# A change to a kernel

A Trainium2 kernel in Tile for eight cores. Each change is traced through the code before it is run; then its result is given, and at the end why.

## The inputs

From the reference program:

~~~python
D_MODEL = 1024
BATCH = 1
SEQ = 2048
DEPTH = 1
CONV_CH = D_MODEL // 2
CONV_K = 31
CONV_GROUPS = 8
POOL_CH = D_MODEL // 2
POOL_WINDOWS = (2, 4, 8, 16)
N_POOL_GROUPS = len(POOL_WINDOWS)
POOL_GROUP_CH = POOL_CH // N_POOL_GROUPS
POOL_GROUP_OUT = D_MODEL // N_POOL_GROUPS
N_BRANCH = 2
COL_A_VAL = CONV_CH
COL_A_GATE = 2 * CONV_CH
COL_POOL = 2 * CONV_CH + POOL_CH
COL_GATE_A = COL_POOL + D_MODEL
IN_COLS = COL_POOL + N_BRANCH * D_MODEL
D_FF = ((8 * D_MODEL // 3 + 127) // 128) * 128
FFN_K = 3
ALPHA = (2.0 * DEPTH) ** 0.25
BETA = (8.0 * DEPTH) ** -0.25
LN_EPS = 1e-5
N_MOD = 6
kernel_name = "hybrid_conformer_pool_deepnorm_adaln_block"
_drawn_inputs = setup_float32
def setup_float32(seed: int = 0) -> dict:
    key = jax.random.key(0)
    ks = jax.random.split(key, 24)
    f32 = jnp.float32
    L = DEPTH
    def nrm(k, shape, scale):
        return jax.random.normal(k, shape, f32) * scale
    def gain(k, shape):
        return 1.0 + 0.05 * jax.random.normal(k, shape, f32)
    return {
        "x": jax.random.normal(ks[0], (BATCH, SEQ, D_MODEL), f32),
        "c": jax.random.normal(ks[1], (BATCH, D_MODEL), f32),
        "w_ada": nrm(ks[2], (L, D_MODEL, N_MOD * D_MODEL), 0.5 * D_MODEL ** -0.5),
        "b_ada": nrm(ks[3], (L, N_MOD * D_MODEL), 0.02),
        "w_in": nrm(ks[4], (L, D_MODEL, IN_COLS), D_MODEL ** -0.5),
        "w_dw_a": nrm(ks[5], (L, CONV_K, CONV_CH), CONV_K ** -0.5),
        "b_dw_a": nrm(ks[6], (L, CONV_CH), 0.02),
        "ln_a_g": gain(ks[7], (L, CONV_CH)),
        "ln_a_b": nrm(ks[8], (L, CONV_CH), 0.02),
        "w_pw_a": nrm(ks[9], (L, CONV_CH, D_MODEL), BETA * CONV_CH ** -0.5),
        "w_pool": nrm(ks[10], (L, N_POOL_GROUPS, POOL_GROUP_CH, POOL_GROUP_OUT), BETA * POOL_GROUP_CH ** -0.5),
        "pool_scale": gain(ks[11], (L, D_MODEL)),
        "w_out": nrm(ks[12], (L, D_MODEL, D_MODEL), BETA * D_MODEL ** -0.5),
        "ln1_g": gain(ks[13], (L, D_MODEL)),
        "ln1_b": nrm(ks[14], (L, D_MODEL), 0.02),
        "w_up": nrm(ks[15], (L, D_MODEL, 2 * D_FF), BETA * D_MODEL ** -0.5),
        "w_dw_f": nrm(ks[16], (L, FFN_K, 2 * D_FF), FFN_K ** -0.5),
        "b_dw_f": nrm(ks[17], (L, 2 * D_FF), 0.02),
        "w_down": nrm(ks[18], (L, D_FF, D_MODEL), BETA * D_FF ** -0.5),
        "ln2_g": gain(ks[19], (L, D_MODEL)),
        "ln2_b": nrm(ks[20], (L, D_MODEL), 0.02),
    }
def setup_float32(seed=0):
    import zlib
    import numpy as np
    out = dict(_drawn_inputs(seed))
    spreads = {}
    factors = {'b_ada': 8.0,
     'b_dw_a': 8.0,
     'ln_a_g': 33.883,
     'ln_a_b': 64.0,
     'pool_scale': 24.919,
     'ln1_b': 2.865,
     'b_dw_f': 28.287,
     'ln2_b': 2.95}
    for name, (base, spread) in spreads.items():
        noise = np.random.default_rng([zlib.crc32(name.encode()), seed]).standard_normal(out[name].shape)
        drawn = base * np.exp(spread * noise) if base else spread * noise
        out[name] = __import__('jax').numpy.asarray(drawn.astype(out[name].dtype))
    for name, factor in factors.items():
        out[name] = (out[name] * factor).astype(out[name].dtype)
    return out
def setup_inputs():
    return {k: jnp.asarray(v).astype(jnp.bfloat16) for k, v in setup_float32(0).items()}
~~~

## The kernel

This version passes the check below. Lines that stand in the diff are not repeated here, as marked.

~~~python
# ... lines 1 to 5 stand in the diff
BF = mybir.dt.bfloat16
F32 = mybir.dt.float32
AF = mybir.ActivationFunctionType
OP = mybir.AluOpType
ALPHA = 2.0 ** 0.25
EPS = 1e-5
NT = 256
HALO = 32
T = NT + HALO
# ... lines 15 to 20 stand in the diff
    bf = ml_dtypes.bfloat16
    ident = np.eye(128, dtype=np.float32)
    i4 = np.zeros((128, 32), np.float32)
    for p in range(128):
        i4[p, p % 32] = 1
    esel = np.zeros((128, 32), np.float32)
    for s in range(4):
        for q in range(8):
            j = 30 - 4 * q - s
            if j >= 0:
                esel[j, s * 8 + q] = 0.5
    shared = np.concatenate([ident, i4, esel], axis=1).astype(bf)
    g = np.zeros((128, 256), np.float32)
    for p in range(128):
        for m in range(128):
# ... lines 36 to 42 stand in the diff
        if r > 0:
            for j in range(2):
                per[r, 2 * (r - 1) + j, 1 + j] = 1.0
        for gi, w in enumerate((2, 4, 8, 16)):
            for t in range(16):
                per[r, :, 3 + gi * 16 + t] = w / min(t + 1, w) if r == 0 else 1.0
    return shared, per, fid
def kernel(tc, ins, outs):
    nc = tc.nc
    out = outs[0]
    shared_np, per_np, fid_np = consts()
    shared_d = nc.inline_tensor(shared_np, name="c_shared")
    per_d = nc.inline_tensor(per_np, name="c_per")
    fid_d = nc.inline_tensor(fid_np, name="c_fid")
    x = ins["x"]
    SYNC = mybir.DependencyInfo(mybir.DependencyClass.Sync, mybir.DependencyReason.DATA)
    def after(later, earlier):
        tc.add_manual_dep(later.ins, earlier.ins.name, SYNC, reason="queue depth")
    with tc.sbuf_pool(name="w", bufs=10) as wp, tc.sbuf_pool(name="k", bufs=1) as kp, \
            tc.sbuf_pool(name="d", bufs=2) as dp, tc.sbuf_pool(name="b", bufs=2) as bp, \
            tc.psum_pool(name="ps", bufs=8) as pp, tc.manual_schedule():
        def bank(shape, dt=F32, name="bank"):
            return pp.tile(shape, dt, tag="bank", name=name)
        c_sb = kp.tile([128, 8], BF, name="c_sb")
        nc.scalar.dma_start(out=c_sb[:], in_=ins["c"][0, :].rearrange("(p j) -> p j", j=8))
        csh = kp.tile([128, 192], BF, name="csh")
        nc.scalar.dma_start(out=csh[:], in_=shared_d[:, :])
        nc.scalar.preload_act_table_set("gelu_apprx_tanh_and_others")
        pid = nc.sync.partition_id()
        xt = kp.tile([128, 3, D], BF, name="xt")
        nc.sync.dma_start(out=xt[:, 0, :], in_=x[0, bass.ds(pid * 256, 128), :])
        wa1 = kp.tile([128, 8, 256], BF, name="wa1")
        nc.sync.dma_start(out=wa1[:], in_=ins["w_ada"][0, :, bass.ds(pid * 256, 256)].rearrange("(p j) n -> p j n", j=8))
        ba = kp.tile([128, 6], BF, name="ba")
        nc.sync.dma_start(out=ba[:, 0:2], in_=ins["b_ada"][0, bass.ds(pid * 256, 256)].rearrange("(p b) -> p b", b=2))
        nc.sync.dma_start(out=xt[:, 1, :], in_=x[0, bass.ds(pid * 256 + 128, 128), :])
        nc.sync.dma_start(out=xt[0:32, 2, :], in_=x[0, bass.ds((pid + 7) % 8 * 256 + 224, 32), :])
        wdw = kp.tile([31, 512], BF, name="wdw")
        nc.sync.dma_start(out=wdw[:], in_=ins["w_dw_a"][0])
        nc.sync.dma_start(out=ba[:, 2:6], in_=ins["b_ada"][0, bass.ds(2048 + pid * 512, 512)].rearrange("(p b) -> p b", b=4))
        ident = csh[:, 0:128]
        i4 = csh[:, 128:160]
        esel = csh[:, 160:192]
        mhalf = kp.tile([128, 4], F32, name="mhalf")
        nc.vector.memset(mhalf[:], -0.5)
        ones_b = kp.tile([128, 1], BF, name="ones_b")
        nc.vector.memset(ones_b[:], 1.0)
        th_c = kp.tile([128, 8], F32, name="th_c")
        nc.scalar.activation(th_c[:], c_sb[:], AF.Tanh, scale=0.5)
        sc_f = kp.tile([128, 8], F32, name="sc_f")
        nc.vector.scalar_tensor_tensor(sc_f[:], th_c[:], 1.0, c_sb[:], OP.add, OP.mult)
        sc = kp.tile([128, 8], BF, name="sc")
        nc.vector.tensor_scalar(sc[:], sc_f[:], 0.5, None, OP.mult)
        def stats(src, n, st, mv):
            for h in range(2):
                nc.vector.bn_stats(st[0:n, h, :], src[h])
            nc.vector.bn_aggr(mv, st[0:n].rearrange("p h f -> p (h f)"))
        st = kp.tile([128, 3, 2, 6], F32, name="st")
        mv = kp.tile([128, 3, 2], F32, name="mv")
        rs = kp.tile([128, 4], F32, name="rs")
        ve = kp.tile([128, 4], F32, name="ve")
        xh = kp.tile([128, 3, D], BF, name="xh", tag="xh")
        def xstats(i):
            n = 128 if i < 2 else 32
            stats([xt[0:n, i, 0:512], xt[0:n, i, 512:1024]], n, st[:, i], mv[0:n, i, :])
            nc.vector.tensor_scalar(ve[0:n, i:i + 1], mv[0:n, i, 1:2], EPS, None, OP.add)
        def xpow(i):
            n = 128 if i < 2 else 32
            nc.gpsimd.tensor_tensor(rs[0:n, i:i + 1], ve[0:n, i:i + 1], mhalf[0:n, 0:1], OP.pow)
        def xnorm(i):
            n = 128 if i < 2 else 32
            nc.vector.tensor_scalar(xh[0:n, i, :], xt[0:n, i, :], mv[0:n, i, 0:1], rs[0:n, i:i + 1], OP.subtract, OP.mult)
        def matvec(wa, nb, boff, name):
            ps = bank([128, nb], name=f"ps_{name}")
            wv_ = wa.rearrange("p j (m b) -> p j b m", b=nb)
            for b in range(nb):
                for j in range(8):
                    nc.tensor.matmul(ps[:, b:b + 1], wv_[:, j, b, :], sc[:, j:j + 1], start=j == 0, stop=j == 7)
            mine = kp.tile([128, nb], F32, name=f"mine_{name}")
            last = nc.vector.tensor_tensor(mine[:], ps[:], ba[:, boff:boff + nb], OP.add)
            return mine, last
        def gather(mine, nb, name):
            every = kp.tile([128, 8, nb], F32, name=f"every_{name}")
            with tc.collective(replica_groups=GROUPS, shared_outs=[every[:]], sems=1) as cc:
# ... lines 127 to 132 stand in the diff
        ev1 = gather(mine1, 2, "m1")
        xnorm(0)
        queue = []
        def stream(out_, in_, gate=None, depth=3):
            d = nc.sync.dma_start(out=out_, in_=in_)
            if gate is not None:
                after(d, gate)
            if len(queue) >= depth:
                after(d, queue[-depth])
            queue.append(d)
        def wpiece(name):
            return wp.tile([128, 4096], BF, tag="w", name=name)
        w_in = ins["w_in"][0].rearrange("(r p b) n -> p r b n", p=128, b=2)
        def kview(t, nk, n):
            return t.rearrange("p (k n) -> p k n", k=nk, n=n)
        wvg = []
        for i in range(2):
            t = wpiece(f"wvg{i}")
            tv = t[:].rearrange("p (h r b n) -> p h r b n", h=2, r=4, b=2)
            for h in range(2):
                for b in range(2):
                    stream(tv[:, h, :, b], w_in[:, :, b, 512 * h + 256 * i:512 * h + 256 * i + 256],
                           gate=mine1_done if not queue else None, depth=5)
            wvg.append(t[:].rearrange("p (h k n) -> p h k n", h=2, k=8))
        wa2 = wpiece("wa2")
        stream(wa2[:].rearrange("p (k n) -> p k n", k=8),
               ins["w_ada"][0, :, bass.ds(2048 + pid * 512, 512)].rearrange("(p j) n -> p j n", j=8), depth=2)
        cper = kp.tile([128, 67], F32, name="cper")
        nc.sync.dma_start(out=cper[:], in_=per_d[bass.ds(pid, 1), :, :].rearrange("o p f -> (o p) f"))
        mask = cper[:, 0:1]
        wcol = {}
        for i, name in enumerate(("wp", "ga0", "ga1", "gb0", "gb1")):
            t = wpiece(name)
            c0 = 1024 + 512 * i
            for b in range(2):
                stream(t[:].rearrange("p (r b n) -> p r b n", r=4, b=2)[:, :, b], w_in[:, :, b, c0:c0 + 512], depth=4)
            wcol[name] = t[:].rearrange("p (k n) -> p k n", k=8)
            if i == 0:
                va = kp.tile([12, 128], BF, name="va")
                for q, n in enumerate(("b_dw_a", "ln_a_g", "ln_a_b")):
                    nc.sync.dma_start(out=va[4 * q:4 * q + 4, :], in_=ins[n][0].rearrange("(k p) -> k p", p=128))
        rows = {}
        def row(n):
            rows[n] = kp.tile([128, D], BF, name=f"row_{n}")
            nc.sync.dma_start(out=rows[n][:], in_=ins[n][0:1, :].partition_broadcast(128))
# ... lines 178 to 229 stand in the diff
                nc.tensor.matmul(psw[32 * s:32 * s + 32, g, :], wdw[:, 32 * g:32 * g + 32], esel[0:31, 8 * s:8 * s + 8],
                                 start=True, stop=True, tile_position=(0, 32 * s), skip_group_check=True)
        wv = kp.tile([128, 16, 8], BF, name="wv")
        nc.scalar.copy(wv[:], psw[:])
        wd_t = bp.tile([128, 4096], BF, tag="big", name="wd")
        wd = wd_t[:].rearrange("p (g q c) -> p g q c", g=16, q=8)
        nc.gpsimd.tensor_tensor(wd.rearrange("p g q c -> p (g q) c"),
                                i4.unsqueeze(1).broadcast_to([128, 128, 32]),
                                wv[:].rearrange("p g q -> p (g q)").unsqueeze(2).broadcast_to([128, 128, 32]), OP.mult)
        hT = kp.tile([128, 8, T], BF, name="hT", tag="hT")
        xv = xh[:].rearrange("p i (r c b) -> p i r b c", r=4, b=2)
        pxs = []
        for k2 in range(4):
# ... lines 243 to 255 stand in the diff
        def proj(w, t0, n, ps):
            for k in range(8):
                nc.tensor.matmul(ps, w[:, k, :], hT[:, k, t0:t0 + n], start=k == 0, stop=k == 7)
        ya = kp.tile([128, 4, T], BF, name="ya")
        for c in range(4):
            w = wvg[c // 2]
            c0 = (c % 2) * 128
            pg = bank([128, T], name="pg")
            proj(w[:, 1, :, c0:c0 + 128], 0, T, pg[:])
            pv = bank([128, T], name="pv")
            proj(w[:, 0, :, c0:c0 + 128], 0, T, pv[:])
            tg = dp.tile([128, T], BF, name="tg")
            nc.scalar.activation(tg[:], pg[:], AF.Tanh, scale=0.5)
            nc.vector.scalar_tensor_tensor(ya[:, c, :], tg[:], 1.0, pv[:], OP.add, OP.mult)
        mine2, _ = matvec(wa2[:].rearrange("p (k n) -> p k n", k=8), 4, 2, "m2")
        ev2 = gather(mine2, 4, "m2")
        nc.vector.tensor_scalar(ya[:, :, 0:HALO], ya[:, :, 0:HALO], mask, None, OP.mult)
        R = kp.tile([128, 4, 4, T], BF, name="R", tag="f")
# ... lines 274 to 282 stand in the diff
            proj(wcol["wp"][:, :, 128 * c:128 * c + 128], 0, T, pu[:])
            nc.scalar.copy(u[:, c, :], pu[:])
        nc.gpsimd.tensor_tensor(u[:, :, 0:HALO], u[:, :, 0:HALO],
                                mask.unsqueeze(2).broadcast_to([128, 4, HALO]), OP.mult)
        cur = u
        for lev in range(4):
            sh = 1 << lev
            lo = (2 << lev) - 1
            nxt = sA if lev % 2 == 0 else sB
            nc.gpsimd.tensor_tensor(nxt[:, lev:4, lo:T], cur[:, lev:4, lo:T], cur[:, lev:4, lo - sh:T - sh], OP.add)
# ... lines 293 to 305 stand in the diff
        vaT = kp.tile([128, 12], F32, name="vaT")
        nc.scalar.copy(vaT[:], psv[:])
        hga = kp.tile([128, 8], F32, name="hga")
        nc.vector.tensor_scalar(hga[:], vaT[:, 4:12], 0.5, None, OP.mult)
        y = kp.tile([128, 2, 4, NT], BF, name="y", tag="y")
        for k in range(4):
            ps = bank([128, NT], name="pconv")
            for q in range(8):
                for g in range(4):
                    nc.tensor.matmul(ps[32 * g:32 * g + 32, :], wd[:, 4 * k + g, q, :],
                                     R[:, k, g, HALO - 4 * q:HALO - 4 * q + NT], start=q == 0, stop=q == 7,
                                     tile_position=(0, 32 * g), skip_group_check=True)
            nc.scalar.activation(y[:, 0, k, :], ps[:], AF.Identity, bias=vaT[:, k:k + 1])
            nc.scalar.activation(y[:, 1, k, :], ps[:], AF.Square, bias=vaT[:, k:k + 1])
        pl = kp.tile([128, 4, NT], BF, name="pl")
        for g in range(4):
# ... lines 322 to 328 stand in the diff
        sc2p = kp.tile([128, 8], F32, name="sc2p")
        nc.vector.tensor_scalar(sc2p[:], ev2[:, 16:24], 1.0, None, OP.add)
# ... lines 331 to 347 stand in the diff
                for k in range(4):
                    nc.tensor.matmul(pst[:, i, j:j + 1], y[:, j, k, 128 * i:128 * i + 128], ones_b[:], start=k == 0, stop=k == 3)
        sst = kp.tile([128, 2, 2], F32, name="sst")
        nc.vector.tensor_scalar(sst[:], pst[:], 1.0 / 512, None, OP.mult)
        m2t = kp.tile([128, 2], F32, name="m2t")
        nc.vector.tensor_tensor(m2t[:], sst[:, :, 0], sst[:, :, 0], OP.mult)
# ... lines 354 to 387 stand in the diff
            ts = slice(128 * i, 128 * i + 128)
            for m in range(0, 8, 2):
                pb = bank([128, 2, 128], name="pb")
                pa = bank([128, 2, 128], name="pa")
                for mm in range(2):
                    nc.tensor.matmul(pb[:, mm, :], wpl[:, m // 2, mm * 128:mm * 128 + 128], pl[:, m // 2, ts], start=True, stop=True)
                for mm in range(2):
                    for k in range(4):
                        nc.tensor.matmul(pa[:, mm, :], wpwv[:, k, 128 * (m + mm):128 * (m + mm) + 128], ya2[:, k, ts], start=k == 0, stop=k == 3)
                mb = dp.tile([128, 2, 128], BF, name="mb")
                nc.vector.scalar_tensor_tensor(mb[:], tab[:, 1, m:m + 2, ts], 1.0, pb[:], OP.add, OP.mult)
                ma = dp.tile([128, 2, 128], BF, name="ma")
                nc.vector.scalar_tensor_tensor(ma[:], tab[:, 0, m:m + 2, ts], 1.0, pa[:], OP.add, OP.mult)
                nc.vector.tensor_tensor(mg[:, m:m + 2, ts], ma[:], mb[:], OP.add)
        x1 = kp.tile([128, 2, D], BF, name="x1")
        xh2 = kp.tile([128, 2, D], BF, name="xh2", tag="xh")
        h2 = kp.tile([128, 8, NT + 2], BF, name="h2")
        x2v = xh2[:].rearrange("p i (r c b) -> p i r b c", r=2, b=4)
        def outproj(i):
            pm = []
            for h in range(2):
                ps = bank([128, 512], name="pm")
                nc.tensor.matmul(ps[:], ident, xt[:, i, 512 * h:512 * h + 512], start=True, stop=False)
                for k in range(8):
                    nc.tensor.matmul(ps[:], mg[:, k, 128 * i:128 * i + 128],
                                     wo[k // 4][:, (k % 4) * 1024 + 512 * h:(k % 4) * 1024 + 512 * h + 512],
                                     start=False, stop=k == 7)
                pm.append(ps)
            return pm
        def midln(i, pm):
            s_ = dp.tile([128, 2, 2, 6], F32, name="ms")
            a_ = dp.tile([128, 2, 4], F32, name="ma_")
            stats([p[:] for p in pm], 128, s_[:, 0], a_[:, 0, 0:2])
            nc.vector.tensor_scalar(a_[:, 0, 2:3], a_[:, 0, 1:2], EPS / ALPHA ** 2, None, OP.add)
            nc.gpsimd.tensor_tensor(a_[:, 0, 3:4], a_[:, 0, 2:3], mhalf[:, 0:1], OP.pow)
            lt = [dp.tile([128, 512], F32, name="lt", tag="lt") for h in range(2)]
            for h in range(2):
                sl = slice(512 * h, 512 * h + 512)
                nc.vector.scalar_tensor_tensor(lt[h][:], pm[h][:], a_[:, 0, 0:1], rows["ln1_g"][:, sl], OP.subtract, OP.mult)
            for h in range(2):
                sl = slice(512 * h, 512 * h + 512)
                nc.vector.scalar_tensor_tensor(x1[:, i, sl], lt[h][:], a_[:, 0, 3:4], rows["ln1_b"][:, sl], OP.mult, OP.add)
                nc.vector.bn_stats(s_[:, 1, h, :], x1[:, i, sl])
            nc.vector.bn_aggr(a_[:, 1, 0:2], s_[:, 1].rearrange("p h f -> p (h f)"))
            nc.vector.tensor_scalar(a_[:, 1, 2:3], a_[:, 1, 1:2], EPS, None, OP.add)
            nc.gpsimd.tensor_tensor(a_[:, 1, 3:4], a_[:, 1, 2:3], mhalf[:, 0:1], OP.pow)
            for h in range(2):
# ... lines 435 to 456 stand in the diff
        pm0 = outproj(0)
        f = kp.tile([128, NFF, NT], BF, name="f", tag="f")
# ... lines 459 to 465 stand in the diff
            nc.tensor.transpose(psf[:, j, :], vf[:, j, :], ident[0:44, 0:44])
# ... lines 467 to 477 stand in the diff
        ph = bank([128, 8, 2], name="ph")
        halv = hal[:].rearrange("q (r c b) -> q r b c", r=2, b=4)
        for k in range(8):
            nc.tensor.matmul(ph[:, k, :], halv[:, k // 4, k % 4, :], selb[:], start=True, stop=True)
# ... lines 482 to 511 stand in the diff
            v = upchunk(j, 0)
            gl = dp.tile([128, NT], BF, name="gl")
            nc.scalar.activation(gl[:], g[:], AF.Gelu_apprx_tanh)
# ... lines 515 to 521 stand in the diff
                nc.tensor.matmul(ps[64 * h:64 * h + 64, :], ident[:, m0:m0 + 64], x1[:, i, 512 * h:512 * h + 512],
                                 start=True, stop=False, tile_position=(0, 64 * h), skip_group_check=True)
            for j in range(NFF):
                for h in range(2):
# ... lines 526 to 540 stand in the diff
            nc.gpsimd.tensor_tensor(a_[:, 7:8], a_[:, 6:7], mhalf[:, 0:1], OP.pow)
            t = dp.tile([128, 512], F32, name="lt", tag="lt")
# ... lines 543 to 558 stand in the diff
~~~

## The check

Each version is built for the chip and then run in the instruction-level simulator with its race detector on. The run must end, and the outputs must be finite and agree with the reference within bounds. A version can fail by a data race, a semaphore race, a deadlock, NaN or inf, wrong values, a read of memory that it has not written, or a refusal by the build. The simulator fills memory that was never written with NaN and refuses most reads of bytes that still belong to an earlier tile. Tile gives a tile its slot at its first write; tiles of one tag take their slots in the order in which the code first writes them, while other ready work may be reordered; a deadlock over slots is found when the kernel is built.

## Change 1, to the kernel above

~~~diff
--- before.py
+++ after.py
@@ -1,5 +1,7 @@
 import numpy as np
 import ml_dtypes
+from concourse.libnrt import ArmIdentity
+from concourse.kernels.custom_comms.operand import get_peer_info
 import concourse.bass as bass
 import concourse.tile as tile
 from concourse import mybir
@@ -15,6 +17,7 @@
 NFF = 22
 D = 1024
 GROUPS = [list(range(8))]
+BY_LOGICAL = {ArmIdentity(k, n=128).logical: ArmIdentity(k, n=128).pa for k in range(128)}
 def input_shard_spec():
     return {}
 def consts():
@@ -36,7 +39,7 @@
             if p % 64 == m % 64:
                 g[p, m] = 0.5
                 g[p, 128 + m] = 0.5 if p < 64 else -0.5
-    fid = np.concatenate([ident, g], axis=1)
+    fid = g
     per = np.zeros((8, 128, 1 + 2 + 64), np.float32)
     for r in range(8):
         per[r, :, 0] = 0.0 if r == 0 else 1.0
@@ -127,6 +130,11 @@
                 inc = cc.remote_dma_broadcast_einops(every[:], mine[:], remote_sem=cc.sems[0], repeat="R p f -> S p R f")
                 cc.wait_inc(cc.sems[0], inc, acquire=[every[:]])
             return every[:].rearrange("p r b -> p (r b)")
+        def warm(n):
+            ps = bank([128, 512], name="warm")
+            for _ in range(n):
+                nc.tensor.matmul(ps[:], ident, xt[:, 0, 0:512], start=True, stop=True)
+        warm(4)
         xstats(0)
         xpow(0)
         mine1, mine1_done = matvec(wa1[:], 2, 0, "m1")
@@ -178,52 +186,64 @@
         wpool = kp.tile([128, 4, 256], BF, name="wpool")
         nc.sync.dma_start(out=wpool[:], in_=ins["w_pool"][0].rearrange("g c d -> c g d"))
         row("pool_scale")
-        wpw = wpiece("wpw")
-        stream(wpw[:].rearrange("p (k n) -> p k n", k=4), ins["w_pw_a"][0].rearrange("(k p) n -> p k n", p=128), depth=2)
         wo = []
-        for i in range(2):
+        def load_wo(i):
             t = wpiece(f"wo{i}")
             stream(t[:].rearrange("p (k n) -> p k n", k=4),
                    ins["w_out"][0, 512 * i:512 * i + 512, :].rearrange("(k p) n -> p k n", p=128), depth=2)
             wo.append(t)
+        load_wo(0)
+        wpw = wpiece("wpw")
+        stream(wpw[:].rearrange("p (k n) -> p k n", k=4), ins["w_pw_a"][0].rearrange("(k p) n -> p k n", p=128), depth=2)
+        load_wo(1)
         row("ln1_g")
         row("ln1_b")
         vf = kp.tile([44, 4, 128], BF, name="vf")
         for j in range(3):
             nc.sync.dma_start(out=vf[:, j, :], in_=ins["w_dw_f"][0, j].rearrange("(k p) -> k p", p=128))
         nc.sync.dma_start(out=vf[:, 3, :], in_=ins["b_dw_f"][0].rearrange("(k p) -> k p", p=128))
-        fid = kp.tile([128, 384], F32, name="fid")
-        nc.sync.dma_start(out=fid[:], in_=fid_d[:, :])
-        ident_f = fid[:, 0:128]
-        wup = []
+        wup, wdn = [], []
         w_up = ins["w_up"][0].rearrange("(r p b) n -> p r b n", p=128, b=4)
-        for i in range(11):
+        def load_up(i):
             t = wpiece(f"wup{i}")
             tv = t[:].rearrange("p (h r b n) -> p h r b n", h=2, r=2, b=4)
             for h in range(2):
                 for r in range(2):
                     stream(tv[:, h, r], w_up[:, r, :, 2816 * h + 256 * i:2816 * h + 256 * i + 256], depth=7)
             wup.append(t[:].rearrange("p (h k n) -> p h k n", h=2, k=8))
-            if i == 1:
-                row2 = {}
-                for n in ("ln2_g", "ln2_b"):
-                    row2[n] = kp.tile([128, 512], BF, name=f"row_{n}")
-                    for h in range(2):
-                        nc.sync.dma_start(out=row2[n][64 * h:64 * h + 64, :],
-                                          in_=ins[n][0:1, 512 * h:512 * h + 512].partition_broadcast(64))
-        wdn = []
-        for i in range(6):
+        def load_down(i):
             t = wpiece(f"wdn{i}")
             nk = 4 if i < 5 else 2
             stream(t[:, 0:nk * 1024].rearrange("p (k n) -> p k n", k=nk),
-                   ins["w_down"][0, 512 * i:512 * i + 128 * nk, :].rearrange("(k p) n -> p k n", p=128), depth=2)
+                   ins["w_down"][0, 512 * i:512 * i + 128 * nk, :].rearrange("(k p) n -> p k n", p=128), depth=3)
             wdn.append(t)
+        load_up(0)
+        load_up(1)
+        load_down(0)
+        fid = kp.tile([128, 256], F32, name="fid")
+        nc.sync.dma_start(out=fid[:], in_=fid_d[:, :])
+        row2 = {}
+        for n in ("ln2_g", "ln2_b"):
+            row2[n] = kp.tile([128, 512], BF, name=f"row_{n}")
+            for h in range(2):
+                nc.sync.dma_start(out=row2[n][64 * h:64 * h + 64, :],
+                                  in_=ins[n][0:1, 512 * h:512 * h + 512].partition_broadcast(64))
+        load_up(2)
+        for i in range(1, 6):
+            load_down(i)
+            load_up(i + 2)
+        for i in range(8, 11):
+            load_up(i)
+        hs = kp.tile([32, 4], F32, name="hs")
+        nc.scalar.activation(xh[0:32, 2, :], xt[0:32, 2, :], AF.Identity, accum_out=hs[:, 0:1])
         xstats(1)
         xpow(1)
-        xstats(2)
+        nc.vector.tensor_scalar(hs[:, 1:2], hs[:, 0:1], -1.0 / D, None, OP.mult)
+        nc.scalar.activation(xh[0:32, 2, :], xt[0:32, 2, :], AF.Square, bias=hs[:, 1:2], accum_out=hs[:, 2:3])
+        xnorm(1)
+        nc.vector.tensor_scalar(ve[0:32, 2:3], hs[:, 2:3], 1.0 / D, EPS, OP.mult, OP.add)
         xpow(2)
-        xnorm(1)
-        xnorm(2)
+        nc.vector.tensor_scalar(xh[0:32, 2, :], xt[0:32, 2, :], hs[:, 1:2], rs[0:32, 2:3], OP.add, OP.mult)
         psw = bank([128, 16, 8], name="psw")
         for s in range(4):
             for g in range(16):
@@ -243,13 +263,15 @@
             ps = bank([128, 2, T], BF, name="ps_xT")
             pxs.append(ps)
         for i, n, o in ((0, 128, 32), (1, 128, 160), (2, 32, 0)):
+            if i == 1:
+                warm(4)
             for k in range(8):
                 nc.tensor.transpose(pxs[k // 2][:, k % 2, o:o + n], xv[0:n, i, k // 2, k % 2, :], ident[0:n, 0:n])
         sc1p = kp.tile([128, 8], F32, name="sc1p")
         nc.vector.tensor_scalar(sc1p[:], ev1[:, 8:16], 1.0, None, OP.add)
         for k in range(8):
             src = pxs[k // 2][:, k % 2, :]
-            if k % 2 == 0:
+            if k in (0, 2, 4, 5, 7):
                 nc.vector.tensor_scalar(hT[:, k, :], src, sc1p[:, k:k + 1], ev1[:, k:k + 1], OP.mult, OP.add)
             else:
                 nc.scalar.activation(hT[:, k, :], src, AF.Identity, bias=ev1[:, k:k + 1], scale=sc1p[:, k:k + 1])
@@ -274,9 +296,9 @@
         for s in range(4):
             for g in range(4):
                 nc.vector.tensor_copy(R[32 * s:32 * s + 32, :, g, s:T], ya[32 * g:32 * g + 32, :, 0:T - s])
-        u_t = kp.tile([128, 4, T], F32, name="u")
-        sA_t = kp.tile([128, 4, T], F32, name="sA")
-        sB_t = kp.tile([128, 4, T], F32, name="sB")
+        u_t = kp.tile([128, 4, T], F32, name="u", tag="t_u")
+        sA_t = kp.tile([128, 4, T], F32, name="sA", tag="t_sA")
+        sB_t = kp.tile([128, 4, T], F32, name="sB", tag="t_sB")
         u, sA, sB = u_t[:], sA_t[:], sB_t[:]
         for c in range(4):
             pu = bank([128, T], name="pu")
@@ -293,13 +315,15 @@
             cur = nxt
         tab_t = bp.tile([128, 4096], BF, tag="big", name="tab")
         tab = tab_t[:].rearrange("p (a m t) -> p a m t", a=2, m=8)
+        def gate_half(ab, i, half):
+            w = wcol[("ga0", "ga1", "gb0", "gb1")[2 * ab + half]]
+            ps = bank([128, 4, 128], name="pgate")
+            for mm in range(4):
+                proj(w[:, :, 128 * mm:128 * mm + 128], HALO + 128 * i, 128, ps[:, mm, :])
+            nc.scalar.activation(tab[:, ab, 4 * half:4 * half + 4, 128 * i:128 * i + 128], ps[:], AF.Tanh, scale=0.5)
         def gates(ab, i):
-            for half in range(2):
-                w = wcol[("ga0", "ga1", "gb0", "gb1")[2 * ab + half]]
-                ps = bank([128, 4, 128], name="pgate")
-                for mm in range(4):
-                    proj(w[:, :, 128 * mm:128 * mm + 128], HALO + 128 * i, 128, ps[:, mm, :])
-                nc.scalar.activation(tab[:, ab, 4 * half:4 * half + 4, 128 * i:128 * i + 128], ps[:], AF.Tanh, scale=0.5)
+            gate_half(ab, i, 0)
+            gate_half(ab, i, 1)
         gates(0, 1)
         psv = bank([128, 12], BF, name="psv")
         nc.tensor.transpose(psv[:], va[:], ident[0:12, 0:12])
@@ -322,7 +346,9 @@
             sw = sA if g % 2 == 0 else sB
             nc.vector.tensor_tensor(sw[:, g, HALO:HALO + 16], sw[:, g, HALO:HALO + 16], cper[:, 3 + 16 * g:19 + 16 * g], OP.mult)
             nc.vector.scalar_tensor_tensor(pl[:, g, :], sw[:, g, HALO:T], 1.0 / (2 << g), u[:, g, HALO:T], OP.mult, OP.subtract)
-        gates(1, 1)
+        wpl = kp.tile([128, 4, 256], BF, name="wpl")
+        nc.vector.scalar_tensor_tensor(wpl[:].rearrange("p g d -> p (g d)"), wpool[:].rearrange("p g d -> p (g d)"), 2.0,
+                                       rows["pool_scale"][:], OP.mult, OP.mult)
         gb = kp.tile([128, 16], BF, name="gb")
         nc.vector.tensor_scalar(gb[:, 0:8], ev2[:, 0:8], 0.25 / ALPHA, None, OP.mult)
         nc.vector.tensor_scalar(gb[:, 8:16], ev2[:, 24:32], 1.0 / ALPHA, None, OP.mult)
@@ -331,17 +357,7 @@
         sh2 = ev2[:, 8:16]
         sh2m = kp.tile([128, 8], F32, name="sh2m")
         nc.vector.tensor_scalar(sh2m[:], sh2, mask, None, OP.mult)
-        grow = kp.tile([128, 2, D], BF, name="grow")
-        for gi in range(2):
-            for r in range(2):
-                ps = bank([128, 128, 4], name="ps_g")
-                for b in range(4):
-                    k = 8 * gi + 4 * r + b
-                    nc.tensor.matmul(ps[:, :, b], gb[:, k:k + 1].broadcast_to([128, 128]), ident, start=True, stop=True)
-                nc.scalar.copy(grow[:, gi, 512 * r:512 * r + 512], ps[:].rearrange("p n b -> p (n b)"))
-        def prescale(eng, t, k0, k1, gi):
-            v = t[:, 1024 * k0:1024 * k1].rearrange("p (k n) -> p k n", n=1024)
-            eng.tensor_tensor(v, v, grow[:, gi:gi + 1, :].broadcast_to([128, k1 - k0, D]), OP.mult)
+        gate_half(1, 1, 0)
         pst = bank([128, 2, 2], name="pst")
         for i in range(2):
             for j in range(2):
@@ -354,34 +370,49 @@
         vt = kp.tile([128, 2], F32, name="vt")
         nc.vector.tensor_tensor(vt[:], sst[:, :, 1], m2t[:], OP.subtract)
         nc.vector.tensor_scalar(vt[:], vt[:], 0.0, EPS, OP.max, OP.add)
-        rr = kp.tile([128, 2, 2], F32, name="rr")
-        nc.gpsimd.tensor_tensor(rr[:, 0, :], vt[:], mhalf[:, 0:2], OP.pow)
-        nc.vector.scalar_tensor_tensor(rr[:, 1, :], sst[:, :, 0], -1.0, rr[:, 0, :], OP.mult, OP.mult)
-        wpl = kp.tile([128, 4, 256], BF, name="wpl")
-        nc.vector.scalar_tensor_tensor(wpl[:].rearrange("p g d -> p (g d)"), wpool[:].rearrange("p g d -> p (g d)"), 2.0,
-                                       rows["pool_scale"][:], OP.mult, OP.mult)
-        prescale(nc.gpsimd, wo[0], 0, 2, 0)
+        rr = kp.tile([128, 2], F32, name="rr")
+        nc.gpsimd.tensor_tensor(rr[:], vt[:], mhalf[:, 0:2], OP.pow)
+        rb = kp.tile([128, 2, 2], BF, name="rb")
+        nc.vector.scalar_tensor_tensor(rb[:, 1, :], sst[:, :, 0], -1.0, rr[:], OP.mult, OP.mult)
+        nc.vector.tensor_copy(rb[:, 0, :], rr[:])
+        grow = kp.tile([128, 2, D], BF, name="grow")
+        for gi in range(2):
+            for r in range(2):
+                ps = bank([128, 128, 4], name="ps_g")
+                for b in range(4):
+                    k = 8 * gi + 4 * r + b
+                    nc.tensor.matmul(ps[:, :, b], gb[:, k:k + 1].broadcast_to([128, 128]), ident, start=True, stop=True)
+                nc.scalar.copy(grow[:, gi, 512 * r:512 * r + 512], ps[:].rearrange("p n b -> p (n b)"))
+        def prescale(eng, t, k0, k1, gi):
+            v = t[:, 1024 * k0:1024 * k1].rearrange("p (k n) -> p k n", n=1024)
+            eng.tensor_tensor(v, v, grow[:, gi:gi + 1, :].broadcast_to([128, k1 - k0, D]), OP.mult)
+        prescale(nc.vector, wo[0], 0, 2, 0)
+        prescale(nc.vector, wo[0], 2, 4, 0)
+        gate_half(1, 1, 1)
+        prs = bank([128, 2, 2, 128], name="prs")
+        RS = kp.tile([128, 2, 2, 128], BF, name="RS")
+        for i in (1, 0):
+            for j in range(2):
+                nc.tensor.matmul(prs[:, i, j, :], rb[:, j, i:i + 1].broadcast_to([128, 128]), ident, start=True, stop=True)
+        nc.vector.tensor_copy(RS[:, 1], prs[:, 1])
+        ya2 = kp.tile([128, 4, NT], BF, name="ya2")
+        def ynorm(i):
+            ts = slice(128 * i, 128 * i + 128)
+            t1 = kp.tile([128, 4, 128], BF, name="t1", tag="t1")
+            nc.vector.tensor_tensor(t1[:], y[:, 0, :, ts], RS[:, i, 0:1, :].broadcast_to([128, 4, 128]), OP.mult)
+            nc.vector.tensor_tensor(t1[:], t1[:], RS[:, i, 1:2, :].broadcast_to([128, 4, 128]), OP.add)
+            t2 = kp.tile([128, 4, 128], BF, name="t2", tag="t2")
+            z = kp.tile([128, 4, 128], BF, name="z", tag="z")
+            for k in range(4):
+                nc.scalar.activation(t2[:, k, :], t1[:, k, :], AF.Tanh, bias=hga[:, 4 + k:5 + k], scale=hga[:, k:k + 1])
+                nc.vector.tensor_scalar(z[:, k, :], t1[:, k, :], vaT[:, 4 + k:5 + k], vaT[:, 8 + k:9 + k], OP.mult, OP.add)
+            nc.vector.scalar_tensor_tensor(ya2[:, :, ts], t2[:], 1.0, z[:], OP.add, OP.mult)
+        gate_half(0, 0, 0)
+        ynorm(1)
+        nc.vector.tensor_copy(RS[:, 0], prs[:, 0])
         prescale(nc.gpsimd, wo[1], 0, 2, 0)
-        gates(0, 0)
-        prs = bank([128, 2, NT], name="prs")
-        for j in range(2):
-            for i in range(2):
-                nc.tensor.matmul(prs[:, j, 128 * i:128 * i + 128], rr[:, j, i:i + 1].broadcast_to([128, 128]), ident_f,
-                                 start=True, stop=True)
-        RS = kp.tile([128, 2, NT], BF, name="RS")
-        nc.vector.tensor_copy(RS[:], prs[:])
-        ya2 = kp.tile([128, 4, NT], BF, name="ya2")
-        for k in range(4):
-            t1 = dp.tile([128, NT], BF, name="t1")
-            nc.vector.tensor_tensor(t1[:], y[:, 0, k, :], RS[:, 0, :], OP.mult)
-            nc.vector.tensor_tensor(t1[:], t1[:], RS[:, 1, :], OP.add)
-            t2 = dp.tile([128, NT], BF, name="t2")
-            nc.scalar.activation(t2[:], t1[:], AF.Tanh, bias=hga[:, 4 + k:5 + k], scale=hga[:, k:k + 1])
-            z = dp.tile([128, NT], BF, name="z")
-            nc.vector.tensor_scalar(z[:], t1[:], vaT[:, 4 + k:5 + k], vaT[:, 8 + k:9 + k], OP.mult, OP.add)
-            nc.vector.scalar_tensor_tensor(ya2[:, k, :], t2[:], 1.0, z[:], OP.add, OP.mult)
-        prescale(nc.vector, wo[0], 2, 4, 0)
-        prescale(nc.vector, wo[1], 2, 4, 0)
+        prescale(nc.gpsimd, wo[1], 2, 4, 0)
+        gate_half(0, 0, 1)
         mg = kp.tile([128, 8, NT], BF, name="mg")
         wpwv = wpw[:].rearrange("p (k n) -> p k n", k=4)
         def merge(i):
@@ -435,22 +466,25 @@
                 sl = slice(512 * h, 512 * h + 512)
                 nc.vector.tensor_scalar(xh2[:, i, sl], x1[:, i, sl], a_[:, 1, 0:1], a_[:, 1, 3:4], OP.subtract, OP.mult)
         def h2T(i):
-            for k2 in range(4):
-                ps = bank([128, 2, 128], BF, name="ps_h2")
-                for kk in range(2):
-                    k = 2 * k2 + kk
-                    nc.tensor.transpose(ps[:, kk, :], x2v[:, i, k // 4, k % 4, :], ident)
-                k = 2 * k2
-                dst = slice(2 + 128 * i, 130 + 128 * i)
-                nc.vector.tensor_scalar(h2[:, k, dst], ps[:, 0, :], sc2p[:, k:k + 1], sh2[:, k:k + 1], OP.mult, OP.add)
-                nc.scalar.activation(h2[:, k + 1, dst], ps[:, 1, :], AF.Identity, bias=sh2[:, k + 1:k + 2], scale=sc2p[:, k + 1:k + 2])
+            ps = bank([128, 8, 128], BF, name="ps_h2")
+            dst = slice(2 + 128 * i, 130 + 128 * i)
+            for k in range(8):
+                nc.tensor.transpose(ps[:, k, :], x2v[:, i, k // 4, k % 4, :], ident)
+            for k in range(8):
+                if k in (0, 2, 4, 5, 7):
+                    nc.vector.tensor_scalar(h2[:, k, dst], ps[:, k, :], sc2p[:, k:k + 1], sh2[:, k:k + 1], OP.mult, OP.add)
+                else:
+                    nc.scalar.activation(h2[:, k, dst], ps[:, k, :], AF.Identity, bias=sh2[:, k:k + 1], scale=sc2p[:, k:k + 1])
         merge(1)
+        ynorm(0)
         pm1 = outproj(1)
         midln(1, pm1)
         hal = kp.tile([16, D], BF, name="hal")
         with tc.collective(replica_groups=GROUPS, shared_outs=[hal[:]], sems=1) as cc:
             inc = cc.remote_dma_broadcast_einops(hal[:], xh2[126:128, 1, :], remote_sem=cc.sems[0], repeat="R p f -> S (R p) f")
             cc.wait_inc(cc.sems[0], inc, acquire=[hal[:]])
+        prescale(nc.gpsimd, wdn[0], 0, 2, 1)
+        prescale(nc.gpsimd, wdn[0], 2, 4, 1)
         gates(1, 0)
         merge(0)
         h2T(1)
@@ -459,7 +493,7 @@
         def up_mm(ps, j, h, c0, c1):
             w = wup[j // 2]
             for k in range(8):
-                nc.tensor.matmul(ps[:, c0:c1], w[:, h, k, (j % 2) * 128:(j % 2) * 128 + 128], h2[:, k, c0:c1],
+                nc.tensor.matmul(ps, w[:, h, k, (j % 2) * 128:(j % 2) * 128 + 128], h2[:, k, c0:c1],
                                  start=k == 0, stop=k == 7)
         psf = bank([128, 4, 44], BF, name="psf")
         for j in range(4):
@@ -467,11 +501,13 @@
         vfT = kp.tile([128, 4, 44], F32, name="vfT")
         nc.scalar.copy(vfT[:], psf[:])
         midln(0, pm0)
-        first = [(0, 1), (0, 0), (1, 1), (1, 0)]
-        held = {}
-        for j, h in first:
-            held[j, h] = bank([128, NT + 2], name="pup")
-            up_mm(held[j, h], j, h, 130, 258)
+        early = [(j, h) for j in range(6) for h in (1, 0)]
+        pre = [kp.tile([128, 4, T], F32, name=f"pre{i}", tag=f"t_{n}") for i, n in enumerate(("u", "sA", "sB"))]
+        upre = {jh: pre[n // 4][:, n % 4, 0:NT + 2] for n, jh in enumerate(early)}
+        for jh in early:
+            ps = bank([128, 128], name="pup1")
+            up_mm(ps[:], *jh, 130, 258)
+            nc.scalar.copy(upre[jh][:, 130:258], ps[:])
         h2T(0)
         selb = kp.tile([16, 2], BF, name="selb")
         nc.vector.tensor_copy(selb[:], cper[0:16, 1:3])
@@ -482,30 +518,38 @@
         hh = kp.tile([128, 8, 2], F32, name="hh")
         nc.vector.tensor_tensor(hh[:], ph[:], sc2p[:].unsqueeze(2).broadcast_to([128, 8, 2]), OP.mult)
         nc.vector.tensor_tensor(h2[:, :, 0:2], hh[:], sh2m[:].unsqueeze(2).broadcast_to([128, 8, 2]), OP.add)
-        for i in range(6):
+        for i in range(1, 6):
             nk = 4 if i < 5 else 2
             for k in range(0, nk, 2):
                 prescale(nc.gpsimd, wdn[i], k, k + 2, 1)
+        def early_rest(jh):
+            ps = bank([128, 130], name="pup0")
+            up_mm(ps[:], *jh, 0, 130)
+            nc.scalar.copy(upre[jh][:, 0:130], ps[:])
         def upchunk(j, h):
-            if (j, h) in held:
-                ps = held[j, h]
-                up_mm(ps, j, h, 0, 130)
+            if (j, h) in upre:
+                u_ = upre[j, h]
             else:
                 ps = bank([128, NT + 2], name="pup")
-                up_mm(ps, j, h, 0, 258)
+                up_mm(ps[:], j, h, 0, 258)
+                u_ = ps[:]
             m = 22 * h + j
             a = dp.tile([128, NT], BF, name="fa")
-            nc.scalar.activation(a[:], ps[:, 2:NT + 2], AF.Identity, bias=vfT[:, 3, m:m + 1], scale=vfT[:, 2, m:m + 1])
+            nc.scalar.activation(a[:], u_[:, 2:NT + 2], AF.Identity, bias=vfT[:, 3, m:m + 1], scale=vfT[:, 2, m:m + 1])
             b = dp.tile([128, NT], BF, name="fb")
-            nc.vector.scalar_tensor_tensor(b[:], ps[:, 1:NT + 1], vfT[:, 1, m:m + 1], a[:], OP.mult, OP.add)
+            nc.vector.scalar_tensor_tensor(b[:], u_[:, 1:NT + 1], vfT[:, 1, m:m + 1], a[:], OP.mult, OP.add)
             c = dp.tile([128, NT], BF, name=f"fc{h}")
-            nc.vector.scalar_tensor_tensor(c[:], ps[:, 0:NT], vfT[:, 0, m:m + 1], b[:], OP.mult, OP.add)
+            nc.vector.scalar_tensor_tensor(c[:], u_[:, 0:NT], vfT[:, 0, m:m + 1], b[:], OP.mult, OP.add)
             return c
+        for jh in early[:4]:
+            early_rest(jh)
         pend = None
         def finish(p):
             j, gl, v = p
             nc.vector.tensor_tensor(f[:, j, :], gl[:], v[:], OP.mult)
         for j in range(NFF):
+            for jh in early[2 * j + 4:2 * j + 6]:
+                early_rest(jh)
             g = upchunk(j, 1)
             if pend is not None:
                 finish(pend)
@@ -515,7 +559,7 @@
             pend = (j, gl, v)
         finish(pend)
         outv = out[0].rearrange("(r q m) (h d) -> q h m r d", r=8, q=4, h=2)
-        def down(q):
+        def down(q, mid=None):
             i, m0 = q // 2, 64 * (q % 2)
             ps = bank([128, 512], name="pd")
             for h in range(2):
@@ -526,15 +570,23 @@
                     o = (j % 4) * 1024 + 512 * h
                     nc.tensor.matmul(ps[64 * h:64 * h + 64, :], f[:, j, 64 * q:64 * q + 64], wdn[j // 4][:, o:o + 512],
                                      start=False, stop=j == NFF - 1, tile_position=(0, 64 * h), skip_group_check=True)
+                if j == 5 and mid is not None:
+                    mid()
             return ps
-        def endln(q, ps):
+        recs = []
+        for q in range(4):
+            rec_t = wpiece(f"rec{q}")
+            recs.append(rec_t[:].rearrange("p (r d) -> p r d", r=8))
+        def endstats(ps):
             s_ = dp.tile([128, 6], F32, name="es")
             nc.vector.bn_stats(s_[:], ps[:])
             a_ = dp.tile([128, 8], F32, name="ea")
             nc.vector.bn_aggr(a_[:, 0:2], s_[:])
+            return a_
+        def endln(q, ps, a_, cc):
             pg = bank([128, 4], name="pgm")
-            nc.tensor.matmul(pg[:, 0:2], fid[:, 128:256], a_[:, 0:2], start=True, stop=True)
-            nc.tensor.matmul(pg[:, 2:3], fid[:, 256:384], a_[:, 0:1], start=True, stop=True)
+            nc.tensor.matmul(pg[:, 0:2], fid[:, 0:128], a_[:, 0:2], start=True, stop=True)
+            nc.tensor.matmul(pg[:, 2:3], fid[:, 128:256], a_[:, 0:1], start=True, stop=True)
             nc.vector.tensor_copy(a_[:, 2:5], pg[:, 0:3])
             nc.vector.scalar_tensor_tensor(a_[:, 5:6], a_[:, 4:5], a_[:, 4:5], a_[:, 3:4], OP.mult, OP.add)
             nc.vector.tensor_scalar(a_[:, 6:7], a_[:, 5:6], EPS / ALPHA ** 2, None, OP.add)
@@ -543,16 +595,29 @@
             nc.vector.scalar_tensor_tensor(t[:], ps[:], a_[:, 2:3], row2["ln2_g"][:], OP.subtract, OP.mult)
             o = dp.tile([128, 512], BF, name="o")
             nc.vector.scalar_tensor_tensor(o[:], t[:], a_[:, 7:8], row2["ln2_b"][:], OP.mult, OP.add)
-            rec_t = wpiece(f"rec{q}")
-            rec = rec_t[:].rearrange("p (r d) -> p r d", r=8)
-            with tc.collective(replica_groups=GROUPS, shared_outs=[rec], sems=1) as cc:
-                inc = cc.remote_dma_broadcast_einops(rec, o[:], remote_sem=cc.sems[0], repeat="R p f -> S p R f")
-                cc.wait_inc(cc.sems[0], inc, acquire=[rec])
-            nc.sync.dma_start(out=outv[q, 0], in_=rec[0:64])
-            nc.scalar.dma_start(out=outv[q, 1], in_=rec[64:128])
-        prev = None
-        for q in range(4):
-            ps = down(q)
-            if prev is not None:
-                pass
-            endln(q, ps)
+            for arm in tc.SwitchCoreId([mybir.EngineType.Pool], n=128):
+                rank = arm.logical % 8
+                if rank:
+                    root = BY_LOGICAL[arm.logical - rank]
+                    peer = get_peer_info(arm.pa, root)
+                    cc.remote_dma(recs[q][:, rank, :], o[:], remote_sem=cc.sems[q], pid=peer.peer_pid,
+                                  routing_id=peer.peer_routing_id, dma_engine_mask=peer.peer_dma_mask)
+                else:
+                    if q == 0:
+                        cc.wait_entry_barrier(synchronizes=recs)
+                    inc = 0
+                    for r in range(1, 8):
+                        inc += bin(get_peer_info(BY_LOGICAL[arm.logical + r], arm.pa).peer_dma_mask).count("1")
+                    cc.wait_inc(cc.sems[q], inc, acquire=[recs[q]])
+            for h, eng in ((0, nc.sync), (1, nc.scalar)):
+                eng.dma_start(out=outv[q, h][:, 1:8, :], in_=recs[q][64 * h:64 * h + 64, 1:8, :])
+                eng.dma_start(out=outv[q, h][:, 0, :], in_=o[64 * h:64 * h + 64, :])
+        with tc.collective(replica_groups=GROUPS, shared_outs=recs, sems=4) as cc:
+            ps = down(0)
+            for q in range(4):
+                a_ = endstats(ps)
+                if q < 3:
+                    ps_n = down(q + 1, mid=lambda: endln(q, ps, a_, cc))
+                    ps = ps_n
+                else:
+                    endln(q, ps, a_, cc)
~~~

### Trace

1. Hunks in order. Imports, plus `BY_LOGICAL`. `fid` becomes g only, (128,256). `warm` adds matmuls into tag `bank`. wo0 now loads before wpw. wup and wdn loads interleave in tag `w` (10 slots). Halo-row statistics move to ScalarE through `hs`. hT and h2T copies are split anew. u, sA, sB get tags shared with `pre`. `gate_half` splits the gates. wpl moves earlier and grow later. rr goes through bf16 `rb`, RS is re-laid as [i, j], and `ynorm(i)` appears. wdn[0] is prescaled early. `held` gives way to `upre`. The four end gathers become one collective with 4 semaphores, a switch on core id, sends to one root, and output DMAs.

2. Is `warm` legal? `ident` and `xt[:, 0, 0:512]` are DMA-written before it, and [128,512] F32 is 2048 B, one bank. Each matmul has `start=True`. The second call comes after all four pxs tiles have their first write in the i=0 pass, so at most 4 + psw + 1 banks are live. Closed.

3. Halo row: hs0 = sum x; hs1 = -hs0/1024; Square with bias hs1 gives the sum of (x-mean)^2 in hs2; ve = hs2/1024 + EPS; rs by xpow(2); then (x + hs1)*rs. That equals the old subtract-and-multiply. The scratch output xh[0:32,2,:] is overwritten by the last op before its transpose. `hs` is F32 and every column is written before it is read. Right.

4. Tag `w` in first-write order: wvg0, wvg1, wa2, wp, ga0, ga1, gb0, gb1, wo0, wpw fill 10 slots. Then wo1, up0, up1, wdn0 follow the releases of wvg0, wvg1, wa2, wp; up2 and wdn1 follow ga0 and ga1; up3 and wdn2 follow gb0 and gb1 after `gates(1, 0)`; up4, wdn3, up5 follow wpw, wo0, wo1.
   At up5 the live set is up0..5 and wdn0..3, ten in all. wdn4 needs up0 (after j=1), up6 needs up1, wdn5 up2, up7 up3, and so on to up10 after up6. Then wdn0..5 with up7..10 make ten, and rec0..3 follow up7..10.
   Would a fixed rotation jam, since the 24th tile wdn5 falls on the 14th, wdn0, which `down(3)` still reads? Slots come from a free pool, so freed slots serve and no cycle forms. Six wdn plus four rec is exactly 10.

5. Can Pool block that chain? Pool holds `prescale(nc.gpsimd, wdn[i]...)` for i=1..5, and wdn4 waits for upchunk j=1. The upchunk path uses PE, ScalarE and VectorE only. The earlier wdn[0] prescale needs wdn0, whose slot comes from wp, freed long before. midln(0)'s pow sits behind it and proceeds. No cycle.

6. `rb`: rb[:,0,:] = rr and rb[:,1,:] = -mean*rr. The matmul with a broadcast stationary and `ident` yields rb[n] on every partition. prs is 2*2*128*4 = 2048 B, one bank, and its single-shot matmuls accumulate nothing. RS was bf16 before, so the rounding is of the same size. ynorm(1) reads RS[:,1], and ynorm(0) reads RS[:,0], copied before it. merge(1) follows ynorm(1); merge(0) follows ynorm(0) and `gates(1, 0)`; both halves of (0,0), (1,1) and (0,1) are written first. Holds.

7. `upre`: 12 pairs at pre[n//4][:, n%4, 0:258], and 258 fits in T=288. Columns 130:258 come from h2 columns 130:258 (h2T(1)); 0:130 come after h2T(0) and the halo write of 0:2. The first four pairs are finished before j=0. j=0 adds 4,5; j=1 adds 6,7; j=3 adds 10,11; j=4 takes an empty slice. Chunk j=2 needs 4,5, done at j=0. The last reads of u, sA, sB are the pl ops, earlier. Closed by the loop bounds.

8. h2T: 8*128*2 B = 2048 B, one bank, read by VectorE and ScalarE. The Trainium skill's PSUM page says such reads on one bank collide if concurrent; here Tile serializes two engines within a PSUM tensor. Closed.

9. endln through the lambda: `mid` runs inside `down(q + 1)` at j=5, before `ps = ps_n`, so q, ps and a_ are the old ones. `fid[:, 0:128]` and `fid[:, 128:256]` match the new constant. pgm is a separate bank from pd. Closed.

10. The final collective. With `rank = arm.logical % 8`, a non-zero rank sends `o` to `recs[q][:, rank, :]` at the root. The root's arm alone calls `cc.wait_inc(cc.sems[q], inc, acquire=[recs[q]])`. Each q has its own semaphore, and inc sums seven mask bit counts. Whether those counts equal the increments the builder emits is not printed.
    On the root, slices 1..7 arrive before the output DMAs, and slice 0 is taken from `o`.

11. Who writes recs[q][:, 1:8, :] on ranks 1..7? The old code broadcast to every core and waited on every core. Now remote writes have only the root as destination. Yet `eng.dma_start(out=outv[q, h][:, 1:8, :], in_=recs[q][64 * h:64 * h + 64, 1:8, :])` stands outside the `if`, after the switch, so all eight cores execute it. On rank 3, q=0, no remote DMA lands in rec0 and no acquire occurs; the slot holds a released tile such as wup7. That is a read of bytes the new tile never received on that core, and it recurs for q=1..3. Nothing printed skips the read off the root.
    If it were tolerated, the output of ranks 1..7 would be stale weights, harmless only if the root's output alone is compared. The printed lines do not say which outputs are compared.

12. Does the entry barrier cover the senders? Only the root's arm calls `wait_entry_barrier`; whether `cc.remote_dma` waits by itself is not printed. This ranks below step 11.

13. Weighing: arithmetic, slots and banks hold up. The one place no line closes is the unconditional read of recs on the seven non-root cores, met on every schedule at the first output DMA. The forecast is a refused read of another tile's data; a pass remains possible if stale bytes off the root are tolerated and only the root's output counts.

Verdict before the run: it reads memory that it has not written, or goes out of bounds (chance of passing: 45 in 100).

### Result

The version read memory that it had not written, or went out of bounds.

~~~text
concourse.bass_interp.WorkerFailure: Worker process crashed during simulation: 2 (exit code 1), 3 (exit code 1), 4 (exit code 1)
Worker 2 raised RuntimeError: Attempt to read data for sbuf tensor rec0_2310 (id: 291) accessed memory that's potentially conflicting with
- wup7_287 (line 152, id: 58)
(The other workers' errors are in this exception's `raised`, and on stderr.)
~~~

## Why change 1 failed

Another version passed the same check. Against the failing version:

~~~diff
--- before.py
+++ after.py
@@ -595,11 +595,10 @@
             nc.vector.scalar_tensor_tensor(t[:], ps[:], a_[:, 2:3], row2["ln2_g"][:], OP.subtract, OP.mult)
             o = dp.tile([128, 512], BF, name="o")
             nc.vector.scalar_tensor_tensor(o[:], t[:], a_[:, 7:8], row2["ln2_b"][:], OP.mult, OP.add)
-            for arm in tc.SwitchCoreId([mybir.EngineType.Pool], n=128):
+            for arm in tc.SwitchCoreId([mybir.EngineType.Pool, mybir.EngineType.SP], n=128):
                 rank = arm.logical % 8
                 if rank:
-                    root = BY_LOGICAL[arm.logical - rank]
-                    peer = get_peer_info(arm.pa, root)
+                    peer = get_peer_info(arm.pa, BY_LOGICAL[arm.logical - rank])
                     cc.remote_dma(recs[q][:, rank, :], o[:], remote_sem=cc.sems[q], pid=peer.peer_pid,
                                   routing_id=peer.peer_routing_id, dma_engine_mask=peer.peer_dma_mask)
                 else:
@@ -609,9 +608,10 @@
                     for r in range(1, 8):
                         inc += bin(get_peer_info(BY_LOGICAL[arm.logical + r], arm.pa).peer_dma_mask).count("1")
                     cc.wait_inc(cc.sems[q], inc, acquire=[recs[q]])
-            for h, eng in ((0, nc.sync), (1, nc.scalar)):
-                eng.dma_start(out=outv[q, h][:, 1:8, :], in_=recs[q][64 * h:64 * h + 64, 1:8, :])
-                eng.dma_start(out=outv[q, h][:, 0, :], in_=o[64 * h:64 * h + 64, :])
+                    for h in range(2):
+                        nc.sync.dma_start(out=outv[q, h][:, 0, :], in_=o[64 * h:64 * h + 64, :])
+                    for h in range(2):
+                        nc.sync.dma_start(out=outv[q, h][:, 1:8, :], in_=recs[q][64 * h:64 * h + 64, 1:8, :])
         with tc.collective(replica_groups=GROUPS, shared_outs=recs, sems=4) as cc:
             ps = down(0)
             for q in range(4):
~~~

Rule: the simulator refuses most reads of bytes still held by an earlier tile; it comes from the message and the check's text, and the code makes such a read. After the change, `cc.remote_dma(recs[q][:, rank, :], o[:], ...)` fills `recs` only on the core of rank 0, and `cc.wait_inc(cc.sems[q], inc, acquire=[recs[q]])` stands only in that arm. Yet `eng.dma_start(out=outv[q, h][:, 1:8, :], in_=recs[q][64 * h:64 * h + 64, 1:8, :])` follows the switch, so every core runs it. On ranks 1 to 7 nothing ever wrote those slices. A read after the join waits for the largest count over the arms, and the join pads the other arms up to it; that orders the read and supplies no data. `rec0` took a slot of tag `w` that `wup7` had held, and on worker 2 the read met its bytes. Workers 3 and 4 crashed as well; their errors are not printed. The replaced `remote_dma_broadcast_einops` pushed to every core, which protected the old unconditional read.

The repair adds SP to the switch and issues the output DMAs from SP inside the `else` arm; only the filled core reads. That cures the cause. On a chip the seven other cores would copy stale weights into `outv`. Whether that harms is not settled: the passing version leaves those copies unwritten, which suggests they are not compared, but whether `out` is one tensor per core is not printed.

The trace in hindsight. The forecast was right, by the real cause. Step 11 decided it and even offered `wup7`. False: step 4, "wdn4 needs up0 (after j=1)", and step 5, "wdn4 waits for upchunk j=1". Chunks 0 to 5 read `upre`; the last read of `wup0` is in `for jh in early[:4]: early_rest(jh)`, before the loop over `j`. The finding of no cycle stands. The other recounted numbers hold: wdn5 is the 24th tile, wdn0 the 14th. Steps 10 and 12 left open the mask counts and the senders' barrier; the passing version keeps those lines, so the check accepts them; on a chip, not run. Step 13 spoke of seven cores; the message lists workers 2, 3 and 4.

To carry over. When a broadcast gather becomes a send to one root, list every reader of the destination tile and check that each runs only on the core that receives the data; a padded wait after the join does not write bytes.
